# A change to a kernel

A Trainium2 kernel in raw Bass. Each change is traced through the code before it is run; then its result is given, and at the end why.

## The inputs

From the reference program:

~~~python
D_MODEL = 1024
BATCH = 1
SEQ = 512
DEPTH = 2
CTX_LEN = 256
GRID_W = 64
N_MIXERS = 2
N_HEADS = 8
HEAD_DIM = 64
V_DIM = 2 * HEAD_DIM
QK_WIDTH = N_HEADS * 2 * HEAD_DIM
V_WIDTH = N_HEADS * V_DIM
ROPE_THETA = 10000.0
ROPE_PAIRS = HEAD_DIM // 4
N_FOURIER_GROUPS = 4
FOURIER_GROUP = D_MODEL // N_FOURIER_GROUPS
D_FF = 2816
N_MOD = 9
Q_BLOCK = 128
EPS = 1e-6
N_ATTN_LAYERS = (DEPTH + N_MIXERS - 1) // N_MIXERS
N_FOURIER_LAYERS = DEPTH // N_MIXERS
DEPTH_2 = 1
NSA_HEADS = 8
NSA_KV_HEADS = 2
NSA_GROUP = NSA_HEADS // NSA_KV_HEADS
SWA_HEADS = 8
SWA_KV_HEADS = 2
SWA_GROUP = SWA_HEADS // SWA_KV_HEADS
NSA_WIDTH = NSA_HEADS * HEAD_DIM
SWA_WIDTH = SWA_HEADS * HEAD_DIM
NSA_KV_WIDTH = NSA_KV_HEADS * HEAD_DIM
SWA_KV_WIDTH = SWA_KV_HEADS * HEAD_DIM
CMP_LEN = 32
CMP_STRIDE = 16
CMP_HIDDEN = 256
SLC_LEN = 64
SLC_TOPK = 8
NSA_WINDOW = 256
SLC_QUERY_CHUNK = 64
SWA_WINDOW = 128
BAND_BLOCK = 128
N_GROUPS = 4
EXPERTS_PER_GROUP = 8
EXPERT_TOPK = 2
EXPERT_FF = 256
def setup_inputs(seed=0):
    out = dict(first_inputs(seed))
    for name, value in second_inputs(seed + 1).items():
        if name != "x":
            out[name + "_2"] = value
    return out
def setup_inputs(seed=0):
    import zlib
    import numpy as np
    out = dict(_drawn_inputs(seed))
    spreads = {}
    factors = {'attn_q_g': 4.855,
     'attn_k_g': 4.042,
     'attn_lam_q1': 3.201,
     'attn_lam_k1': 3.914,
     'attn_lam_q2': 3.43,
     'attn_lam_k2': 5.482,
     'norm_mix_g_2': 4.053,
     'cmp_pos_k_2': 6.729,
     'b_group_2': 27.456,
     'b_expert_2': 20.81,
     'norm_final_g_2': 8.048,
     'cmp_pos_v_2': 5.382,
     'sinks_2': 8.0,
     'norm_ffn_g_2': 5.878}
    for name, (base, spread) in spreads.items():
        noise = np.random.default_rng([zlib.crc32(name.encode()), seed]).standard_normal(out[name].shape)
        drawn = base * np.exp(spread * noise) if base else spread * noise
        out[name] = jnp.asarray(drawn.astype(out[name].dtype))
    for name, factor in factors.items():
        out[name] = (out[name] * factor).astype(out[name].dtype)
    return out
~~~

## The kernel

This version passes the check below. Parts that the changes do not touch are left out, as marked.

~~~python
from collections import namedtuple
from contextlib import ExitStack
import numpy as np
import concourse.bass as bass
from concourse import mybir
F32 = mybir.dt.float32
F32R = mybir.dt.float32r
ALU = mybir.AluOpType
ACT = mybir.ActivationFunctionType
AX_X = mybir.AxisListType.X
ds = bass.ds
P = 128
D = 1024
KD = D // P
NX = 512
NY = 256
NT = NX + NY
# ... lines 18 to 22 left out
CMP_BLOCKS = NX // CMP_STRIDE - CMP_LEN // CMP_STRIDE + 1
# ... lines 24 to 31 left out
HEADS = 8
HD = 64
KT = NT // P
LAMBDA_INIT = 0.2
SLOTS = 3
SLOT = 2 * KD * P
# ... lines 38 to 40 left out
        self.sem = ctx.enter_context(nc.semaphore(name))
        self.at = 0
class Ring:
    def __init__(self, ctx, nc):
        self.buf = ctx.enter_context(nc.sbuf_tensor("weights", [P, SLOTS, SLOT], F32))
# ... lines 46 to 65 left out
def build(nc, io, ctx):
    def sb(name, shape, at=ctx, dtype=F32):
# ... lines 68 to 71 left out
    ring_at = nc.sbuf_base - SLOTS * SLOT * 4
    ps = ctx.enter_context(nc.psum_tensor("ps", [P, 8, 512], F32))
# ... lines 74 to 78 left out
    mod_gain = [sb(f"mod_gain{i}", [P, 3, KD, 2 - i]) for i in range(2)]
# ... lines 80 to 91 left out
    gains2 = sb("gains2", [P, 3, KD, 1])
# ... lines 93 to 98 left out
    kc_sb = sb("kc", [P, CMP_BLOCKS])
    vc_sb = sb("vc", [CMP_BLOCKS, 2, HD])
# ... lines 101 to 110 left out
    def placed(name, at, shape, dtype=F32):
        return nc.alloc_sbuf_tensor_at(name, shape, dtype, offset=area + at)[:]
# ... lines 113 to 128 left out
    hbuf = h = big = work = rope = mod_w = cond_row = None
    def stage_buffers(tag, which=("big", "work"), own=None):
        nonlocal hbuf, h, big, work, rope, mod_w, cond_row
        own = ExitStack() if own is None else own
        if "big" in which:
            big = sb("big" + tag, [P, 16 * D], own)
            rope = sb("rope" + tag, [P, 4, NX], own)
        if "work" not in which:
            return own
        hbuf = sb("hbuf" + tag, [P, KD * NT], own)
        h = hbuf[:].rearrange("p (k n) -> p k n", k=KD)
        work = sb("work" + tag, [P, 12 * NT], own)
        mod_w = [work[:, b * 3 * D:(b + 1) * 3 * D].rearrange("p (a k) -> p a k", a=3) for b in range(2)]
        cond_row = work[:, 6 * D:8 * D].rearrange("p (c k) -> p c k", c=2)
        return own
    loaded = count("inputs_loaded")
    tables = count("tables_landed")
    proj_done = [count(f"head_product{s}") for s in range(2)]
    raw_done = [count(f"head_copied{s}") for s in range(2)]
# ... lines 148 to 166 left out
    slab_done = [count(f"slab_product{s}") for s in range(2)]
# ... lines 168 to 193 left out
    fm = {n: count(("mixer_" if n[:3] == "wo_" else "first_") + n) for n in ("scaled", "in_high", "in_low", "w_high",
        "w_low", "product", "evacuated", "head_summed", "head_swapped", "rows_rooted", "rows_ready", "head_turned",
        "head_cos", "head_ready", "head_step", "tables_ready", "v_high", "v_low", "v_product",
        "v_evacuated", "lambda_exp", "scores", "top", "exp", "differences", "turned",
        "turned_copied", "values_done", "out_copied", "out_squared", "out_summed", "out_root", "out_spread",
        "out_normed", "out_high", "out_low", "wo_high", "wo_low", "wo_product", "wo_added",
# ... lines 200 to 205 stand in the diff
        scalar.wait_ge(nm["summed"].sem, i + (nm["summed"].at + 1))
# ... lines 207 to 224 left out
    def keep_busy(pe, n, bank=4):
# ... lines 226 to 270 left out
    def steps_done(eng):
        eng.wait_ge(dve_chain.sem, dve_chain.at)
    def prefetch(sync, first, used):
        for s, src in first:
            sync.wait_ge(ring.used[s], used[s])
            sync.dma_start(ring.buf[:, s, 0:src.shape[1]], src).then_inc(ring.landed[s], 16)
    def first_gu(name, i):
        return [(s, io[name + "_gu"][i, s]) for s in range(2)]
    def open_counts(eng, counts):
        for c in counts:
            eng.sem_inc(c.sem, 1)
# ... lines 282 to 301 left out
        at = ds(tile, n)
# ... lines 303 to 323 left out
    def opening(nxt, scratch, homes, w_high, h_high, h_low, gain, shift):
# ... lines 325 to 342 left out
        opened = {"pe": turn_done + proj_done + slab_done,
                  "vector": hidden_low + act_done + added + mod_used + [mod_summed],
                  "scalar": raw_done + exp_done + turn_ev}
        for counts in opened.values():
# ... lines 347 to 357 left out
        def first_slab(sync, s):
            src = nxt[s][1]
            sync.dma_start(ring.buf[:, s, 0:src.shape[1]], src).then_inc(ring.landed[s], 16)
# ... lines 361 to 434 left out
        def scalar_part(scalar):
# ... lines 436 to 438 left out
            def high(c, k):
# ... lines 440 to 481 left out
        def vector_part(vector):
# ... lines 483 to 503 left out
            def low(c, k):
# ... lines 505 to 526 left out
            vector.reciprocal(inverse[:, 1, 0:NT // P], inverse[:, 0, 0:NT // P]).then_inc(nm["rooted"].sem, 1)
# ... lines 528 to 541 left out
        tables.at = 32
        mod_landed[0].at, mod_landed[1].at = 32, 48
        silu_done.at = 1
        loaded.at = 16
        small_landed.at = 32
        return Opening(order, sync_part, sums, before_step, before_second, scalar_part, vector_part)
    def split_ahead(eng, phases, split, item, before=None, early=False, pause=None):
# ... lines 549 to 580 left out
    def feed_forward(name, i, cols, gain, shift, gate, nxt, mod=None, opened=None, table=None):
        nonlocal mod_w, cond_row
        tag = f"_{name}_{i}"
        own = ExitStack()
        h_high, h_low = (sb(f"h_{p}{tag}", [P, KD, cols], own, F32R) for p in ("high", "low"))
# ... lines 586 to 590 left out
        a_high, a_low = (sb(f"hidden_{p}{tag}", [P, cuts[0], cols], own, F32R) for p in ("high", "low"))
        hidden_at = nc.sbuf_base - 2 * cuts[0] * cols * 4
        w_high, w_low = (sb(f"weights_{p}{tag}", [P, 2, SLOT], own, F32R) for p in ("high", "low"))
# ... lines 594 to 631 left out
        def sum_mod_turn(vector, b, u, first_u, part=sum_mod):
            n, before = MOD_TURN[mod][b], 3 * b
            c = 2 if first_u < both_until else 1
            sums = u * (per * c) + (m0 + (2 - c) * both_until * per + (before + n) * c)
            if part is sum_mod:
                sum_mod(vector, mod, b, u * per + (first_tile + before), n, u * 16 + (l0[b] + 16), sums, c)
            elif part is store_mod:
                store_mod(vector, mod, b, u * per + (first_tile + before), n, sums, c)
# ... lines 640 to 642 left out
        def gate_up(s, j, c):
# ... lines 644 to 652 stand in the diff
                    slab = w[i, ds(t * 2 + (slab0 + 2 + s), 1), :, left:right].rearrange("a p n -> (a p) n")
# ... lines 654 to 656 left out
                for j, ph in enumerate(phases):
                    kind, turns, n1, turn0 = ph[:4]
                    first = 0
                    if j == 0:
                        first = 1
                        load_slab(ph, 0, 0)
                        if table is not None:
                            sync.dma_start(table[0], table[1].rearrange("p k n -> p (k n)")).then_inc(tables.sem, 16)
                        if mod is not None:
                            sync.wait_ge(in_low.sem, j0 + KD * ns)
                            sync.dma_start(cond_row, io["cond"][:, 0:conds, :]).then_inc(small_landed.sem, 16)
                            sync.dma_start(bmod[:], io["b_mod"][mod]).then_inc(small_landed.sem, 16)
                            sync.dma_start(normg[:], io["norm_g"][mod]).then_inc(small_landed.sem, 16)
# ... lines 670 to 694 left out
            def _(pe):
# ... lines 696 to 705 left out
                def slab(ph, t, s, first):
# ... lines 707 to 749 left out
                    mm.then_inc(slab_done[s].sem, 1)
# ... lines 751 to 769 left out
                if ns == 1:
# ... lines 771 to 776 stand in the diff
                    scalar.wait_ge(slab_done[s].sem, t + (c0[s] + ph[2]))
                    scalar.activation(w_high[:, s, 0:n], ring.buf[:, s, 0:n], ACT.Copy).then_inc(high_done[s].sem, 1)
                def item(ph, t, s):
                    kind, turn0 = ph[0], ph[3]
                    if kind == "gate_up":
                        scalar.wait_ge(slab_done[s].sem, t + (c0[s] + ph[2] + 1))
# ... lines 783 to 812 left out
                                early_high(scalar, w_high, 1, k - 1, n0)
# ... lines 814 to 819 stand in the diff
                def split(ph, t, s):
                    n = ph[7][1] - ph[7][0]
                    vector.wait_ge(high_done[s].sem, t + (b0[s] + ph[2] + 1))
                    vector.tensor_tensor(w_low[:, s, 0:n], ring.buf[:, s, 0:n], w_high[:, s, 0:n].bitcast(F32),
                                         ALU.subtract).then_inc(ring.used[s], 1)
                def item(ph, t, s):
# ... lines 826 to 838 left out
                    else:
                        vector.wait_ge(slab_done[s].sem, t + (c0[s] + ph[2] + 1))
# ... lines 841 to 899 left out
        if mod is not None:
# ... lines 901 to 904 left out
        for s in range(2):
            ring.n[s] += slabs_of_slot
            high_done[s].at += slabs_of_slot
            slab_done[s].at += slabs_of_slot
# ... lines 909 to 914 stand in the diff
    def own_rows(c):
        return bones[:, c * HD:c * HD + 1].to_broadcast([P, NX])
    def advance(counts, n):
        for c in counts:
            c.at += n
    def first_mixer(nxt):
        gain, shift, gate = mod_gain[0][:, 1], chunk(0, 3), chunk(0, 5)
# ... lines 922 to 925 left out
        full = placed("first_h", 0, [P, KD, NT])
        rope = placed("rope_tables", 24 * K1, [P, 4, NX])
# ... lines 928 to 939 left out
        for name, at in homes.items():
# ... lines 941 to 960 left out
        UNITS = 4 * KT
# ... lines 962 to 971 left out
        def w_low(eng, i):
            s = i // 2 % 2
            eng.wait_ge(fm["w_high"].sem, i + 1)
            high, low = split[home_of[i]]
            if i == 3:
                eng.wait_ge(fm["w_low"].sem, 3)
            eng.tensor_tensor(low, ring.buf[:, s, i % 2 * T1:(i % 2 + 1) * T1], high.bitcast(F32), ALU.subtract)\
# ... lines 979 to 987 stand in the diff
                for i in range(2, 14):
                    s = i % 2
                    src = io["w_qk"][i] if i < 8 else io["w_v"][i - 8] if i < 12 else io["w_o"][i - 12]
                    if i < 10:
                        sync.wait_ge(fm["w_low"].sem, 2 * i - 2)
# ... lines 993 to 996 left out
            def _(pe):
                sum_squares(pe, NT)
                spread_roots(pe, NT)
                keep_busy(pe, 9)
                def weights(i):
                    pe.wait_ge(fm["w_low"].sem, i + 1)
# ... lines 1003 to 1019 left out
                def turn_head(i):
                    hd, which = i % HEADS, i // HEADS
                    pe.wait_ge(fm["rows_ready"].sem, 1 + which)
                    if i > 0:
                        pe.wait_ge(fm["head_ready"].sem, i)
# ... lines 1025 to 1065 left out
                for z in range(UNITS):
# ... lines 1067 to 1072 left out
                    else:
                        pe.wait_ge(fm["v_evacuated"].sem, z - 3)
# ... lines 1075 to 1083 left out
                    if z in BK:
# ... lines 1085 to 1090 stand in the diff
                    if last_use(i) is not None:
                        scalar.wait_ge(fm["product"].sem, last_use(i) + 1)
                    scalar.activation(split[home_of[i]][0], ring.buf[:, s, i % 2 * T1:(i % 2 + 1) * T1], ACT.Copy)\
                        .then_inc(fm["w_high"].sem, 1)
# ... lines 1095 to 1156 left out
                for z in range(UNITS):
                    scalar.wait_ge(fm["v_product"].sem, z + 1)
                    v, m = z // KT, z % KT
                    scalar.activation(V[:, m, v * 2 * P:(v + 1) * 2 * P], ps[:, z % 4, 0:2 * P], ACT.Copy)\
                        .then_inc(fm["v_evacuated"].sem, 1)
# ... lines 1162 to 1167 left out
                        v_split(2 + z // KT)
# ... lines 1169 to 1174 stand in the diff
                    hd, which = i % HEADS, i // HEADS
                    T = (Q, K)[which]
                    gpsimd.wait_ge(fm["head_swapped"].sem, i + 1)
                    gpsimd.tensor_tensor(T[:, hd, 0:NX], T[:, hd, 0:NX], rope[:, which, :], ALU.mult)\
                        .then_inc(fm["head_cos"].sem, 1)
            @block.vector
            def _(vector):
# ... lines 1182 to 1212 left out
                def finish_head(i):
# ... lines 1214 to 1216 left out
                    if i > 0:
                        vector.wait_ge(fm["head_ready"].sem, i)
# ... lines 1219 to 1230 left out
                    vector.tensor_tensor(T[:, hd, 0:NX], part, ps[:, 7, :], ALU.mult).then_inc(fm["head_ready"].sem, 1)
# ... lines 1232 to 1272 left out
                vector.wait_ge(fm["head_ready"].sem, 2 * HEADS)
# ... lines 1274 to 1278 left out
        sc = ps[:, 0:4, :].rearrange("p (c b) n -> p c (b n)", c=2)
# ... lines 1280 to 1288 stand in the diff
                    sync.dma_start(ring.buf[:, s, :], io["w_o"][i]).then_inc(ring.landed[s], 16)
# ... lines 1290 to 1295 stand in the diff
                        pe.wait_ge(fm["top"].sem, 2 * u)
# ... lines 1297 to 1350 left out
                def three(m, k):
# ... lines 1352 to 1357 left out
                    if k == KD - 1:
                        mm.then_inc(fm["wo_product"].sem, 1)
# ... lines 1360 to 1373 left out
                pe.wait_ge(fm["wo_added"].sem, 6)
# ... lines 1375 to 1380 stand in the diff
                    if q == 0 and hd > 1:
                        scalar.wait_ge(fm["values_done"].sem, hd - 1)
                    scalar.activation(aT[hd % 2][:, :, q * P:(q + 1) * P], tp[:, 0:NT].rearrange("p (m n) -> p m n", m=KT),
# ... lines 1384 to 1389 left out
                def wo_split(s):
                    scalar.wait_ge(ring.landed[s % 2], 16 * (n1[s % 2] + s // 2 + 1))
                    if s >= 2:
                        scalar.wait_ge(fm["wo_product"].sem, 2 * (s - 2) + 2)
# ... lines 1394 to 1418 left out
                for m in range(KD):
                    if m == KD - 1:
                        scalar.activation(warm[:, 0:1], eps[:], ACT.Sqrt)
                    scalar.wait_ge(fm["wo_added"].sem, m + 1)
# ... lines 1423 to 1428 stand in the diff
                def wo_split(s):
# ... lines 1430 to 1432 left out
                def residual(m):
                    vector.wait_ge(fm["wo_product"].sem, m + 1)
# ... lines 1435 to 1497 left out
                residual(6)
# ... lines 1499 to 1504 stand in the diff
        for name, n in (("wo_high", 4), ("wo_low", 4), ("wo_product", KD), ("wo_added", KD)):
            fm[name].at += n
    feature_table = ring.buf[:, 2, 0:D]
    def fourier_mixer(nxt):
        gain, shift, gate = mod_gain[1][:, 1], chunk(1, 3), chunk(1, 5)
# ... lines 1510 to 1512 left out
        Y_high, Y_low = (placed(f"fourier_{p}", at * K1, [P, groups, TT, C], F32R) for p, at in (("high", 0), ("low", 32)))
        full = placed("fourier_input", 48 * K1, [P, KD, NX])
        cd_high, cd_low = (placed(f"dft_feature_{p}", at * K1, [P, 2, C], F32R) for p, at in (("high", 64), ("low", 68)))
        cn = placed("dft_token", 88 * K1, [P, 2 * TT, NX])
        cn_high, cn_low = (placed(f"dft_token_{p}", at * K1, [P, 2 * TT, NX], F32R) for p, at in (("high", 72), ("low", 88)))
        h_high, h_low = (placed(f"fourier_h_{p}", at * K1, [P, KD, NX], F32R) for p, at in (("high", 104), ("low", 120)))
        F_high, F_low = (placed(f"fourier_out_{p}", at * K1, [P, KD, NX], F32R) for p, at in (("high", 104), ("low", 120)))
        w_high = [nc.alloc_sbuf_tensor_at("fourier_w_high0", [P, SLOT], F32R, offset=ring_at + 2 * SLOT * 4)[:]] + \
            [placed(f"fourier_w_high{n}", 16 * (n - 1) * K1, [P, SLOT], F32R) for n in (1, 2, 3)]
        w_low = [placed("fourier_w_low0", 64 * K1, [P, SLOT], F32R)] + \
            [placed(f"fourier_w_low{n}", (16 * n - 8) * K1, [P, SLOT], F32R) for n in (1, 2, 3)]
        names = (scaled, in_high, in_low, nm["early_high"], nm["early_low"], proj_done[0], raw_done[0], raw_done[1],
                 fm["wo_high"], fm["wo_low"], fm["wo_product"], fm["wo_added"])
# ... lines 1526 to 1534 stand in the diff
                    sync.wait_ge(ring.used[n % 2], n0[n % 2] + 1)
                    sync.dma_start(ring.buf[:, n % 2, :], io["w_f"][n]).then_inc(ring.landed[n % 2], 16)
                prefetch(sync, nxt, [n + 2 for n in n0])
            @block.tensor
            def _(pe):
# ... lines 1540 to 1547 left out
                for u in range(units):
# ... lines 1549 to 1552 left out
                    if u >= 6:
                        pe.wait_ge(low.sem, b0 + u - 5)
# ... lines 1555 to 1559 left out
                for m in range(KD):
                    g, half = m // 2, m % 2 * P
                    pe.wait_ge(low.sem, b0 + max(TT * (g + 1), units + m - 5))
# ... lines 1563 to 1568 left out
                def out(m, k):
# ... lines 1570 to 1573 left out
                    if k == KD - 1:
                        mm.then_inc(fm["wo_product"].sem, 1)
                for n in range(4):
                    pe.wait_ge(fm["wo_low"].sem, k0 + n + 1)
                    pe.sem_inc(ring.used[n % 2], 1)
                    if n == 0:
                        pe.wait_ge(low.sem, b0 + units + 6)
                        for k in range(KD):
                            pe.wait_ge(low.sem, b0 + units + k + 1)
# ... lines 1583 to 1589 left out
                            out(m, k)
# ... lines 1591 to 1596 stand in the diff
                        .then_inc(in_high.sem, 1)
                def evacuate(i):
                    scalar.wait_ge(product.sem, p0 + i + 1)
                    bank = ps[:, i % 6, :]
                    if i < units:
                        scalar.activation(Y_high[:, i // TT, i % TT, :], bank, ACT.Copy).then_inc(high.sem, 1)
                    else:
                        scalar.activation(F_high[:, i - units, :], bank, ACT.Copy).then_inc(high.sem, 1)
# ... lines 1605 to 1611 left out
                scalar.activation(cd_high.rearrange("p k n -> p (k n)"), feature_table, ACT.Copy).then_inc(nm["early_high"].sem, 1)
# ... lines 1613 to 1629 left out
                for m in range(KD):
# ... lines 1631 to 1634 left out
                    scalar.wait_ge(fm["wo_added"].sem, r0 + m + 1)
# ... lines 1636 to 1641 stand in the diff
                    .then_inc(nm["early_low"].sem, 1)
# ... lines 1643 to 1648 left out
            def _(vector):
# ... lines 1650 to 1657 left out
                def evacuate(i):
                    vector.wait_ge(high.sem, a0 + i + 1)
                    bank = ps[:, i % 6, :]
                    if i < units:
                        at = (slice(None), i // TT, i % TT, slice(None))
                        vector.tensor_tensor(Y_low[at], bank, Y_high[at].bitcast(F32), ALU.subtract).then_inc(low.sem, 1)
                    else:
                        k = i - units
                        vector.tensor_tensor(F_low[:, k, :], bank, F_high[:, k, :].bitcast(F32), ALU.subtract).then_inc(low.sem, 1)
# ... lines 1667 to 1670 left out
                def residual(m):
                    vector.wait_ge(fm["wo_product"].sem, o0 + m + 1)
# ... lines 1673 to 1700 left out
        squares_taken()
# ... lines 1702 to 1707 stand in the diff
        TT, LP, NB, K1 = NX // P, CMP_LEN // 2, CMP_BLOCKS, 1024
        phases = [("queries", 2, 0, F[:, 0:8], HD ** -0.5, ACT.Copy), ("keys", 2, 2, F[:, 8:16], 1.0, ACT.Copy),
                  ("gates", 4, 4, G, 1.0, ACT.Sigmoid)]
        turns = 8
        h_high, h_low = split_h
        w_high, w_low = split_w
        w = io["w_in"]
        raw = ring.buf[:].rearrange("p s n -> p (s n)")[:, 0:KD * 3 * P].rearrange("p (k n) -> p k n", k=KD)
        v_low = nc.alloc_sbuf_tensor_at("value_w_low", [P, KD, 3 * P], F32R, offset=ring_at)[:]
        v_parts = [(0, 5, nc.alloc_sbuf_tensor_at("value_w_high0", [P, 5, 3 * P], F32R, offset=ring_at + 2 * SLOT * 4)[:]),
# ... lines 1718 to 1722 left out
        spare = ring.buf[:, 1, SLOT // 2:]
# ... lines 1724 to 1727 left out
        n0 = list(ring.n)
        norm_names = (scaled, in_high, in_low)
# ... lines 1730 to 1738 stand in the diff
                sync.dma_start(dist, io["dist"]).then_inc(tables.sem, 16)
                with sync.Fori(0, turns - 1) as t:
# ... lines 1741 to 1744 left out
                def hidden_weights(v):
                    sync.wait_ge(proj_done[v].sem, p0[v] + 2 * turns)
# ... lines 1747 to 1753 left out
                sync.wait_ge(proj_done[0].sem, p0[0] + 2 * turns + 7)
                prefetch(sync, nxt, [n + turns for n in n0])
            @block.tensor
            def _(pe):
# ... lines 1758 to 1760 left out
                def slab(t, s, first):
                    if not first:
                        pe.wait_ge(ring.used[s], t + (n0[s] + 1))
                    pe.wait_ge(raw_done[s].sem, t * 2 + r0[s])
                    def three(j, k):
# ... lines 1766 to 1770 left out
                        if k == KD - 1:
                            mm.then_inc(proj_done[s].sem, 1)
# ... lines 1773 to 1788 left out
                def hidden(v):
# ... lines 1790 to 1794 left out
                    mm.then_inc(proj_done[0].sem, 1)
                def values(m):
# ... lines 1797 to 1803 left out
                    mm.then_inc(proj_done[0].sem, 1)
# ... lines 1805 to 1814 left out
                for s in range(2):
                    pe.wait_ge(raw_done[s].sem, r0[s] + 2 * turns)
                pe.wait_ge(dve_chain.sem, y0 + 2)
                values(0)
                pe.wait_ge(raw_done[0].sem, r0[0] + 2 * turns + 2)
# ... lines 1820 to 1832 left out
                mm.then_inc(proj_done[0].sem, 1)
                values(2)
# ... lines 1835 to 1840 stand in the diff
                    scalar.activation(w_high[:, s, :], ring.buf[:, s, :], ACT.Copy).then_inc(high_done[s].sem, 1)
                def item(ph, t, s):
                    _, _, n1, dst, scale, func = ph
                    for j in range(2):
                        scalar.wait_ge(proj_done[s].sem, t * 2 + (p0[s] + 2 * n1 + j + 1))
                        scalar.sem_inc(room_act.sem, 1)
                        scalar.activation(dst[:, ds(t * 4 + (2 * s + j), 1), :].rearrange("p a n -> p (a n)"),
                                          ps[:, 2 * s + j, :], func, scale=scale).then_inc(raw_done[s].sem, 1)
# ... lines 1849 to 1860 left out
                def value_rows(m, product):
                    scalar.wait_ge(proj_done[0].sem, n + product)
                    scalar.activation(V2[:, m, :], ps[:, m, 0:3 * P], ACT.Copy).then_inc(raw_done[0].sem, 1)
# ... lines 1864 to 1868 left out
                for a, b, high in v_parts:
                    scalar.activation(high, raw[:, a:b, :], ACT.Copy).then_inc(high_done[0].sem, 1)
                for v in range(2):
                    scalar.wait_ge(proj_done[0].sem, n + v + 1)
                    scalar.activation(hid[0:2 * NB, v, :], ps[0:2 * NB, 5 + v, 0:CMP_HIDDEN], ACT.Silu)\
                        .then_inc(raw_done[0].sem, 1)
# ... lines 1875 to 1880 left out
                scalar.wait_ge(proj_done[0].sem, n + 5)
                scalar.activation(kcT, ps[:, 5, 0:NB], ACT.Copy).then_inc(raw_done[0].sem, 1)
                scalar.activation(vc, ps[0:NB, 6, 0:2 * HD].rearrange("p (g n) -> p g n", g=2), ACT.Copy).then_inc(raw_done[0].sem, 1)
                value_rows(2, 6)
                value_rows(3, 7)
                scalar.wait_ge(raw_done[0].sem, r + 8)
            @block.vector
            def _(vector):
# ... lines 1889 to 1905 left out
                for s in range(2):
                    vector.wait_ge(raw_done[s].sem, r0[s] + 8)
                for v in range(2):
                    for g in range(2):
                        for a in range(2):
                            half = slice(a * HD, (a + 1) * HD)
                            for e in range(2):
                                rows = F[half, 11 + 2 * v + g, e * CMP_STRIDE:e * CMP_STRIDE + NB * CMP_STRIDE]
# ... lines 1914 to 1919 left out
                for i, (a, b, high) in enumerate(v_parts):
                    vector.wait_ge(high_done[0].sem, b0[0] + turns + i + 1)
# ... lines 1922 to 1927 stand in the diff
                gpsimd.wait_ge(turn_done[0].sem, u0 + 1)
                make_alibi(gpsimd, F, 0)
# ... lines 1930 to 1936 left out
        advance(proj_done, 2 * turns)
        advance(raw_done, 2 * turns)
# ... lines 1939 to 1943 left out
        proj_done[0].at += 7
        raw_done[0].at += 8
        turn_done[0].at += 3
# ... lines 1947 to 1952 stand in the diff
        return CMP_BLOCKS if br == 0 else (min(q, BACK[br]) + 1) * P
    def alibi(F, t, b, br):
        spare = rope[:].rearrange("p a n -> p (a n)")[:, 12 * P:]
        odd = F[:, 11:16, :].rearrange("p k n -> p (k n)")
        near = hbuf[:, KD * NX:] if t % 2 else odd
# ... lines 1958 to 1981 left out
    def slab_low(eng, i, w_high, w_low, h0):
        s = i % 2
        eng.wait_ge(fm["wo_high"].sem, h0 + i + 1)
        eng.tensor_tensor(w_low[s], ring.buf[:, s, :], w_high[s].bitcast(F32), ALU.subtract)\
            .then_inc(fm["wo_low"].sem, 1)
    def branches(block, F, V2, kcT, vc, Oab, O_high, O_low, w_high, w_low):
        TT = NX // P
        UNITS = TT * TT
# ... lines 1990 to 2000 left out
        for u in range(UNITS):
            q = u % TT
            blocks = [(br, a) for br in (3, 1, 2) for a in range(width(br, q) // P)]
            own = [blocks[i:i + 2] for i in range(0, len(blocks), 2)]
# ... lines 2005 to 2008 left out
        for u in range(UNITS):
# ... lines 2010 to 2012 left out
        def probs(q, b, br):
            return work[:, where[q, b, br]:where[q, b, br] + width(br, q)]
# ... lines 2015 to 2019 left out
        def landing(c):
# ... lines 2021 to 2028 stand in the diff
                    pe.wait_ge(bm["scores_read"].sem, 8 * u)
                for br, b in ((1, 0), (1, 1), (2, 0), (2, 1), (3, 0), (0, 1), (0, 0), (3, 1)):
# ... lines 2031 to 2033 left out
                    key = kcT[half[b], :] if br == 0 else F[half[b], 7 + br, (q + 1) * P - width(br, q):(q + 1) * P]
                    pe.matmul(score_bank(q, b, br), F[half[b], t + (4 if br == 3 else 0), tok], key, start=True, stop=True)\
# ... lines 2036 to 2050 left out
            def weigh(c):
# ... lines 2052 to 2058 left out
                for br, a in blks:
                    own = [j for d in of_unit[u] for j in chunks[d][1] if (j[0] == 3) == (br == 3)]
# ... lines 2061 to 2072 left out
            for u in range(UNITS):
                if u + 2 < UNITS:
# ... lines 2075 to 2079 left out
                    if c > of_unit[u][0]:
                        weigh(c - 1)
# ... lines 2082 to 2087 stand in the diff
                gpsimd.wait_ge(bm["weighted"].sem, 4 * u + 4)
                for br in (3, 0, 1, 2):
# ... lines 2090 to 2093 left out
                if u in (3, 7):
# ... lines 2095 to 2100 stand in the diff
                vector.wait_ge(c.sem, c.at)
            def bias(u):
# ... lines 2103 to 2106 left out
                for b, br, s0, s1 in ((0, 1, 1, 0), (1, 1, 0, 1), (1, 2, 0, 3), (1, 0, 0, 3), (0, 2, 4, 0), (0, 0, 4, 0),
# ... lines 2108 to 2111 left out
                    d = alibi(F, t, b, br)
# ... lines 2113 to 2145 left out
            for u in range(UNITS):
                if u + 2 < UNITS:
                    bias(u + 2)
                copy(of_unit[u][2:4])
                if u + 1 < UNITS:
                    weights(u + 1)
                copy(of_unit[u][4:])
                if u == UNITS - 3:
                    output_low(0)
                if u == UNITS - 2:
                    slab_low(vector, 0, w_high, w_low, h0)
            for t in range(1, TT):
# ... lines 2158 to 2163 stand in the diff
                scalar.wait_ge(bm["biased"].sem, 3 * u + 3)
# ... lines 2165 to 2169 left out
            def output(u):
                t, q = u // TT, u % TT
                scalar.wait_ge(bm["values"].sem, u + 1)
                scalar.activation(Oab[:, t:2 * TT:TT, q * P:(q + 1) * P],
                                  ps[:, 5, 0:2 * P].rearrange("p (o n) -> p o n", o=2), ACT.Copy)\
                    .then_inc(bm["out_copied"].sem, 1)
            def output_high(t):
                scalar.wait_ge(bm["out_copied"].sem, TT * t + TT)
                for k in (t, t + TT):
                    scalar.activation(O_high[:, k, :], Oab[:, k, :], ACT.Copy).then_inc(in_high.sem, 1)
# ... lines 2180 to 2210 left out
    def merge_and_route(block, G, O_high, O_low, U_high, U_low, w_high, w_low):
# ... lines 2212 to 2216 left out
        wr, rb, rev, base, slot_no, before, slot_table = (dst for dst, _, _ in router_tables())
# ... lines 2218 to 2241 left out
        placed = part(NA * P).rearrange("p (c n) -> p c n", c=NA)
# ... lines 2243 to 2257 left out
        if True:
            @block.sync
            def _(sync):
                for i in range(2, 8):
                    sync.wait_ge(fm["wo_product"].sem, o0 + 2 * i - 2)
                    sync.dma_start(ring.buf[:, i % 2, :], io["w_ab"][i] if i < 4 else io["w_o2"][i - 4]).then_inc(ring.landed[i % 2], 16)
# ... lines 2264 to 2271 left out
                sync.wait_ge(fm["wo_product"].sem, o0 + 2 * KD)
# ... lines 2273 to 2282 left out
            def _(vector):
                def U_parts(m):
                    vector.wait_ge(in_high.sem, g0 + KD + m + 1)
                    vector.tensor_tensor(U_low[:, m, :], full[m % 2], U_high[:, m, :].bitcast(F32), ALU.subtract).then_inc(in_low.sem, 1)
                slab_low(vector, 1, w_high, w_low, h0)
                for m in range(KD):
                    vector.wait_ge(fm["wo_product"].sem, o0 + m + 1)
# ... lines 2290 to 2303 left out
                for m in range(KD):
                    if m % 2 == 0 and m < 6:
                        slab_low(vector, m // 2 + 5, w_high, w_low, h0)
                    vector.wait_ge(fm["wo_product"].sem, o0 + KD + m + 1)
# ... lines 2308 to 2313 left out
                def over(a, n):
                    return a.unsqueeze(2).to_broadcast([P, TT, n])
# ... lines 2316 to 2326 left out
                vector.wait_ge(proj_done[0].sem, p0 + 1)
# ... lines 2328 to 2398 left out
            def _(scalar):
                slab_high(scalar, 1, w_high, h0, n0)
                for m in range(KD):
# ... lines 2402 to 2404 left out
                    scalar.activation(U_high[:, m, :], full[m % 2], ACT.Copy).then_inc(in_high.sem, 1)
# ... lines 2406 to 2426 left out
            def _(pe):
                def choose(k):
# ... lines 2429 to 2432 left out
                    if k == KD - 1:
                        mm.then_inc(proj_done[0].sem, 1)
# ... lines 2435 to 2447 left out
                for m in range(KD):
# ... lines 2449 to 2456 left out
                    mm.then_inc(fm["wo_product"].sem, 1)
                for m in range(KD):
# ... lines 2459 to 2466 left out
                    mm.then_inc(fm["wo_product"].sem, 1)
# ... lines 2468 to 2529 left out
    def experts(block):
# ... lines 2531 to 2706 left out
    def combine(block):
# ... lines 2708 to 2761 left out
    def two(w, a=0):
# ... lines 2763 to 2800 stand in the diff
    w = w.reshape(k // P, P, m // P // per, per, P)
    return np.ascontiguousarray(w.transpose(2, 1, 3, 0, 4)).reshape(m // P // per, P, per * k)
def columns(v):
    v = v.reshape(v.shape[:-1] + (-1, P))
# ... lines 2805 to 2829 left out
    af, at = 2 * np.pi * (np.outer(f, f) % W) / W, 2 * np.pi * (np.outer(t, t) % NX) / NX
# ... lines 2831 to 2905 left out
    arrays, io = {}, {}
    for name, a in layouts({k: np.asarray(v) for k, v in inputs.items()}).items():
        arrays[f"in_{name}"] = np.ascontiguousarray(a)
        io[name] = nc.dram_tensor(f"in_{name}", a.shape, F32, kind="ExternalInput").ap()
    for name, rows in (("token_rows", NX), ("pair_rows", 2 * NX)):
        io[name] = nc.dram_tensor(name, (rows, D), F32, kind="Internal").ap()
# ... lines 2912 to 2915 left out
~~~

## The check

Each version is built for the chip and then run in the instruction-level simulator with its race detector on. The run must end, and the outputs must be finite and agree with the reference within bounds. A version can fail by a data race, a semaphore race, a deadlock, NaN or inf, wrong values, a read of memory that it has not written, or a refusal by the build. The simulator fills memory that was never written with NaN and refuses most reads of bytes that still belong to an earlier tile.

## Change 1, to the kernel above

~~~diff
--- before.py
+++ after.py
@@ -200,6 +200,12 @@
         "column", "column_step")}
     nm = {n: count("norm_" + n) for n in ("squared", "summed", "sums", "rooted", "spread", "early_high",
                                           "early_low")}
+    ended = []
+    def follows(eng, prior):
+        for c, n in prior:
+            eng.wait_ge(c.sem, n)
+    def ends_with(*counts):
+        ended[:] = [(c, c.at) for c in counts]
     def clear_squares(vector, cols):
         vector.memset(square_sum[:, 0:cols], 0.0).then_inc(nm["summed"].sem, 1)
     def square_tile(scalar, i, x, cols):
@@ -644,9 +650,11 @@
             return ps[:, 3 * s + j, :] if c == 0 else ps[:, 3 * s + 2, j * NY:(j + 1) * NY]
         def down(s, c):
             return ps[:, 3 * s + 2, :] if ns == 1 else ps[:, 3 * s + c, 0:streams[c][1]]
-        with nc.Block() as block:
+        prior = list(ended)
+        if True:
             @block.sync
             def _(sync):
+                follows(sync, prior)
                 def load_slab(ph, t, s):
                     kind, turns, n1, turn0, tiles, w, slab0, (left, right) = ph
                     sync.wait_ge(ring.used[s], t + (n0[s] + n1 + 1))
@@ -771,6 +779,7 @@
                     keep_busy(pe, 9)
             @block.scalar
             def _(scalar):
+                follows(scalar, prior)
                 def split(ph, t, s):
                     n = ph[7][1] - ph[7][0]
                     scalar.wait_ge(ring.landed[s], t * 16 + 16 * (n0[s] + ph[2] + 1))
@@ -814,6 +823,7 @@
                 split_ahead(scalar, phases, split, item, before, True)
             @block.gpsimd
             def _(gpsimd):
+                follows(gpsimd, prior)
                 early_low(gpsimd, w_high, w_low)
             @block.vector
             def _(vector):
@@ -909,6 +919,7 @@
             added[s].at += len(cuts) * dturns * ns
             for cs, n in ((silu_g, ns), (act_done, ns), (hidden_high, 1), (hidden_low, 1)):
                 cs[s].at += KF // 2 * n
+        ends_with(slab_done[1])
         own.close()
     def rows_of(i):
         return xy[:, :, i * P:(i + 1) * P]
@@ -979,9 +990,11 @@
                 .then_inc(fm["w_low"].sem, 1)
         def evacuated_before_key(t):
             return (6, 8)[t] if t < 2 else 7 + t
-        with nc.Block() as block:
+        prior = list(ended)
+        if True:
             @block.sync
             def _(sync):
+                follows(sync, prior)
                 for dst, name in ((bones[:], "bones"), (lamv[:], "lam"), (qkg[:], "qk_gain"),
                                   (subg[:, 0:1], "sub_gain"), (raw_tables, "rope"), (swapped_gain, "qk_gain_swapped")):
                     sync.dma_start(dst, io[name]).then_inc(tables.sem, 16)
@@ -1085,6 +1098,7 @@
                         turn_head(HEADS + BK[z])
             @block.scalar
             def _(scalar):
+                follows(scalar, prior)
                 def w_high(i):
                     s = i // 2 % 2
                     scalar.wait_ge(ring.landed[s], 16 * (n0[s] + i // 4 + 1))
@@ -1169,6 +1183,7 @@
                 scalar.activation(lamt[:, 2:4], lamt[:, 0:2], ACT.Exp).then_inc(fm["lambda_exp"].sem, 1)
             @block.gpsimd
             def _(gpsimd):
+                follows(gpsimd, prior)
                 for i in range(3):
                     w_low(gpsimd, i)
                 for i in range(2 * HEADS):
@@ -1280,9 +1295,12 @@
         tp = ps[:, 4:6, :].rearrange("p b n -> p (b n)")
         out_squares, out_roots = ps[:, 7, 0:tiles], total[:, 1, :]
         n1 = list(ring.n)
-        with nc.Block() as block:
+        ended[:] = [(fm["v_evacuated"], UNITS), (fm["head_ready"], 2 * HEADS)]
+        prior = list(ended)
+        if True:
             @block.sync
             def _(sync):
+                follows(sync, prior)
                 for i in range(2, 4):
                     s = i % 2
                     sync.wait_ge(ring.used[s], n1[s] + 1)
@@ -1290,6 +1308,7 @@
                 prefetch(sync, nxt, [n + 2 for n in n1])
             @block.tensor
             def _(pe):
+                follows(pe, prior)
                 def scores(u):
                     hd, q = u // QT, u % QT
                     if u > 0:
@@ -1375,6 +1394,7 @@
                 keep_busy(pe, 9)
             @block.scalar
             def _(scalar):
+                follows(scalar, prior)
                 def evacuate(u):
                     hd, q = u // QT, u % QT
                     scalar.wait_ge(fm["turned"].sem, u + 1)
@@ -1423,6 +1443,7 @@
                     square_tile(scalar, m, xy[:, m, 0:NX], NX)
             @block.vector
             def _(vector):
+                follows(vector, prior)
                 def output(hd):
                     vector.wait_ge(fm["values_done"].sem, hd + 1)
                     vector.tensor_copy(O[:, hd, :], ps[:, 6, :]).then_inc(fm["out_copied"].sem, 1)
@@ -1499,6 +1520,7 @@
                 add_square(vector, 6, NX)
                 residual(7)
                 vector.wait_ge(fm["wo_added"].sem, KD)
+        ended[:] = [(fm["wo_product"], KD)]
         squares_taken()
         for s in range(2):
             ring.n[s] += 2
@@ -1526,9 +1548,11 @@
         z0, g0, j0, e0, l0, p0, a0, b0, h0, k0, o0, r0 = (c.at for c in names)
         t0, n0 = tables.at, list(ring.n)
         product, high, low = proj_done[0], raw_done[0], raw_done[1]
-        with nc.Block() as block:
+        prior = list(ended)
+        if True:
             @block.sync
             def _(sync):
+                follows(sync, prior)
                 sync.dma_start(gains2[:], io["gains2"]).then_inc(tables.sem, 16)
                 sync.dma_start(cn, io["dft_token"].rearrange("p c t n -> p (c t) n")).then_inc(tables.sem, 16)
                 for n in range(2, 4):
@@ -1591,6 +1615,7 @@
                 keep_busy(pe, 9)
             @block.scalar
             def _(scalar):
+                follows(scalar, prior)
                 def input_high(k):
                     scalar.wait_ge(scaled.sem, z0 + k + 1)
                     scalar.activation(h_high[:, k, :], full[:, k, :], ACT.Identity, bias=shift[:, k, 0:1])\
@@ -1636,6 +1661,7 @@
                     square_tile(scalar, m, xy[:, m, 0:NX], NX)
             @block.gpsimd
             def _(gpsimd):
+                follows(gpsimd, prior)
                 gpsimd.wait_ge(nm["early_high"].sem, e0 + 1)
                 gpsimd.tensor_tensor(cd_low.rearrange("p k n -> p (k n)"), feature_table,
                                      cd_high.rearrange("p k n -> p (k n)").bitcast(F32), ALU.subtract)\
@@ -1702,6 +1728,7 @@
         tables.at += 32
         for c, n in zip(names, (KD, KD, KD, 5, 5, units + KD, units + KD, units + KD, 4, 4, KD, KD)):
             c.at += n
+        ends_with(fm["wo_product"])
         for n in range(2):
             ring.n[n] += 2
     def mixer_inputs(gain, F, G, full, split_h, split_w, V2, kcT, vc, nxt):
@@ -1730,9 +1757,11 @@
         z0, h0, j0 = (c.at for c in norm_names)
         l1 = nm["early_low"].at
         p0, b0, r0 = ([c.at for c in cs] for cs in (proj_done, high_done, raw_done))
-        with nc.Block() as block:
+        prior = list(ended)
+        if True:
             @block.sync
             def _(sync):
+                follows(sync, prior)
                 for dst, name in ((pos, "cmp_pos"), (w2, "cmp_w2"), (dist_c[:], "dist_cmp"), (slopes[:], "slopes"), (sinks[:], "sinks")):
                     sync.dma_start(dst, io[name]).then_inc(tables.sem, 16)
                 sync.wait_ge(nm["sums"].sem, s0 + 1)
@@ -1835,6 +1864,7 @@
                 values(3)
             @block.scalar
             def _(scalar):
+                follows(scalar, prior)
                 def split(ph, t, s):
                     scalar.wait_ge(ring.landed[s], t * 16 + 16 * (n0[s] + ph[2] + 1))
                     scalar.wait_ge(proj_done[s].sem, t * 2 + (p0[s] + 2 * ph[2]))
@@ -1922,6 +1952,7 @@
                     vector.tensor_tensor(v_low[:, a:b, :], raw[:, a:b, :], high.bitcast(F32), ALU.subtract).then_inc(dve_chain.sem, 1)
             @block.gpsimd
             def _(gpsimd):
+                follows(gpsimd, prior)
                 early_low(gpsimd, w_high, w_low)
                 gpsimd.wait_ge(tables.sem, t0 + 6 * 16)
                 gpsimd.wait_ge(t1_done[0].sem, k0 + 16)
@@ -1947,6 +1978,7 @@
         turn_ev[0].at += 3
         high_done[0].at += 2
         dve_chain.at += 2
+        ends_with(proj_done[0], raw_done[0])
     BRANCHES = (0, 1, 2, 3)
     BACK = {1: NX // P, 2: NSA_WINDOW // P, 3: SWA_WINDOW // P}
     def branch_width(br, q):
@@ -2021,8 +2053,10 @@
             return ring.buf[:, 2, (c % 4) * NX:(c % 4 + 1) * NX]
         def copied_chunk(eng, c):
             eng.wait_ge(bm["copied_act" if by_act[c] else "copied_vec"].sem, copied[c])
+        prior = list(ended)
         @block.tensor
         def _(pe):
+            follows(pe, prior)
             def scores(u):
                 t, q = u // TT, u % TT
                 if u > 0:
@@ -2082,6 +2116,7 @@
             weigh(len(chunks) - 1)
         @block.gpsimd
         def _(gpsimd):
+            follows(gpsimd, prior)
             make_alibi(gpsimd, F, 1)
             for u in range(UNITS):
                 q = u % TT
@@ -2095,6 +2130,7 @@
                     make_alibi(gpsimd, F, u // TT + 2)
         @block.vector
         def _(vector):
+            follows(vector, prior)
             def settled(ins, c):
                 ins.then_inc(c.sem, 1)
                 c.at += 1
@@ -2158,6 +2194,7 @@
                 output_low(t)
         @block.scalar
         def _(scalar):
+            follows(scalar, prior)
             def exponentials(u):
                 q = u % TT
                 st = stats[:, q]
@@ -2763,38 +2800,39 @@
         return [(s, w[a + s]) for s in range(2)]
     def chunk(i, j):
         return mods[i][:, j * KD:(j + 1) * KD, :]
-    feed_forward("ffn1", 0, NT, mod_gain[0][:, 0], chunk(0, 0), chunk(0, 2), two(io["w_qk"]), mod=0,
-                 opened=first_gu("ffn1", 0))
-    first_mixer(first_gu("ffn2", 0))
-    feed_forward("ffn2", 0, NX, mod_gain[0][:, 2], chunk(0, 6), chunk(0, 8), first_gu("ffn1", 1), mod=1)
-    feed_forward("ffn1", 1, NX, mod_gain[1][:, 0], chunk(1, 0), chunk(1, 2), two(io["w_f"]), table=(feature_table, io["dft_feature"]))
-    fourier_mixer(first_gu("ffn2", 1))
-    feed_forward("ffn2", 1, NX, mod_gain[1][:, 2], chunk(1, 6), chunk(1, 8), two(io["w_in"]))
-    own = stage_buffers("_2", ("big",))
-    F = big[:, 0:16 * NX].rearrange("p (k n) -> p k n", k=16)
-    G = big[:, 16 * NX:32 * NX].rearrange("p (k n) -> p k n", k=16)
-    V2 = rope[:].rearrange("p a n -> p (a n)")[:, 0:12 * P].rearrange("p (t n) -> p t n", t=4)
-    split_h = [placed(f"mixer_h_{p}", at * 1024, [P, KD, NX], F32R) for p, at in (("high", 72), ("low", 88))]
-    split_w = [placed(f"mixer_w_{p}", at * 1024, [P, 2, SLOT], F32R) for p, at in (("high", 104), ("low", 120))]
-    mixer_inputs(gains2[:, 0], F, G, G[:, 0:KD], split_h, split_w, V2, kc_sb[:], vc_sb[:], two(io["w_ab"]))
-    stage_buffers("_2", ("work",), own)
-    Oab = hbuf[:, 0:KD * NX].rearrange("p (k n) -> p k n", k=KD)
-    work_at = nc.sbuf_base - 12 * NT * 4
-    hbuf_at = work_at - KD * NT * 4
-    big_at = hbuf_at - (4 * NX + 16 * D) * 4
-    def over(name, at, shape):
-        return nc.alloc_sbuf_tensor_at(name, shape, F32R, offset=at)[:]
-    O_high = over("branch_out_high", big_at, [P, KD, NX])
-    O_low = over("branch_out_low", hbuf_at, [P, KD, NX])
-    U_high = over("merged_high", big_at + 4 * D * 4, [P, KD, NX])
-    U_low = over("merged_low", work_at, [P, KD, NX])
-    w_high = [placed("merge_w_high0", 136 * 1024, [P, SLOT], F32R), over("merge_w_high1", hbuf_at + KD * NX * 4, [P, SLOT])]
-    w_low = [nc.alloc_sbuf_tensor_at(f"merge_w_low{s}", [P, SLOT], F32R, offset=ring_at + s * SLOT * 4)[:] for s in range(2)]
     with nc.Block() as block:
-        branches(block, F, V2, kc_sb[:], vc_sb[:], Oab, O_high, O_low, w_high, w_low)
-        merge_and_route(block, G, O_high, O_low, U_high, U_low, w_high, w_low)
-        experts(block)
-        combine(block)
+        feed_forward("ffn1", 0, NT, mod_gain[0][:, 0], chunk(0, 0), chunk(0, 2), two(io["w_qk"]), mod=0,
+                     opened=first_gu("ffn1", 0))
+        first_mixer(first_gu("ffn2", 0))
+        feed_forward("ffn2", 0, NX, mod_gain[0][:, 2], chunk(0, 6), chunk(0, 8), first_gu("ffn1", 1), mod=1)
+        feed_forward("ffn1", 1, NX, mod_gain[1][:, 0], chunk(1, 0), chunk(1, 2), two(io["w_f"]), table=(feature_table, io["dft_feature"]))
+        fourier_mixer(first_gu("ffn2", 1))
+        feed_forward("ffn2", 1, NX, mod_gain[1][:, 2], chunk(1, 6), chunk(1, 8), two(io["w_in"]))
+        own = stage_buffers("_2", ("big",))
+        F = big[:, 0:16 * NX].rearrange("p (k n) -> p k n", k=16)
+        G = big[:, 16 * NX:32 * NX].rearrange("p (k n) -> p k n", k=16)
+        V2 = rope[:].rearrange("p a n -> p (a n)")[:, 0:12 * P].rearrange("p (t n) -> p t n", t=4)
+        split_h = [placed(f"mixer_h_{p}", at * 1024, [P, KD, NX], F32R) for p, at in (("high", 72), ("low", 88))]
+        split_w = [placed(f"mixer_w_{p}", at * 1024, [P, 2, SLOT], F32R) for p, at in (("high", 104), ("low", 120))]
+        mixer_inputs(gains2[:, 0], F, G, G[:, 0:KD], split_h, split_w, V2, kc_sb[:], vc_sb[:], two(io["w_ab"]))
+        stage_buffers("_2", ("work",), own)
+        Oab = hbuf[:, 0:KD * NX].rearrange("p (k n) -> p k n", k=KD)
+        work_at = nc.sbuf_base - 12 * NT * 4
+        hbuf_at = work_at - KD * NT * 4
+        big_at = hbuf_at - (4 * NX + 16 * D) * 4
+        def over(name, at, shape):
+            return nc.alloc_sbuf_tensor_at(name, shape, F32R, offset=at)[:]
+        O_high = over("branch_out_high", big_at, [P, KD, NX])
+        O_low = over("branch_out_low", hbuf_at, [P, KD, NX])
+        U_high = over("merged_high", big_at + 4 * D * 4, [P, KD, NX])
+        U_low = over("merged_low", work_at, [P, KD, NX])
+        w_high = [placed("merge_w_high0", 136 * 1024, [P, SLOT], F32R), over("merge_w_high1", hbuf_at + KD * NX * 4, [P, SLOT])]
+        w_low = [nc.alloc_sbuf_tensor_at(f"merge_w_low{s}", [P, SLOT], F32R, offset=ring_at + s * SLOT * 4)[:] for s in range(2)]
+        if True:
+            branches(block, F, V2, kc_sb[:], vc_sb[:], Oab, O_high, O_low, w_high, w_low)
+            merge_and_route(block, G, O_high, O_low, U_high, U_low, w_high, w_low)
+            experts(block)
+            combine(block)
     own.close()
 def slabs(w, per):
     k, m = w.shape
~~~

### Trace

1. Hunks, in order.
 - `ended`, `follows`, `ends_with`: new host-side helpers. `follows` emits `wait_ge` on existing counts.
 - `feed_forward`: its `nc.Block` becomes `if True`. Sync, scalar and gpsimd get `follows(prior)`; tensor and vector do not. It closes with `ends_with(slab_done[1])`.
 - `first_mixer`, part 1: the same treatment. Part 2 has `ended` = `v_evacuated` 24 and `head_ready` 16, and sync, tensor, scalar and vector follow. It then sets `wo_product` 8.
 - `fourier_mixer`: sync, scalar and gpsimd follow; it ends with `wo_product`.
 - `mixer_inputs`: the same three follow; it ends with `proj_done[0]`, `raw_done[0]`.
 - `branches`: tensor, gpsimd, vector and scalar follow.
 - The call sequence moves into one outer `nc.Block`. No new buffer, bank, operand or shape appears.

2. What goes away is the join of all engines between stages. Each pair of engines at each seam now needs a printed chain. Each engine's own stream keeps its issue order, since the Trainium skill's PSUM page gives strict FIFO for the ScalarE, VectorE and GpSimdE queues and program-order completion of matmuls on TensorE.

3. Are the target values reachable? In `feed_forward`, `slab_done[s].at += slabs_of_slot` runs before `ends_with(slab_done[1])`. `opened` pre-increments `slab_done` by 1, and the code waits `slab_done[s] >= t + c0 + n1` for reuse but `+ 1` for a result. That fits only if `at` equals the real count, 1 at the start. So the target is the true final value.
 - `first_mixer`: `UNITS = 4 * KT = 24` scalar increments of `v_evacuated`, and 16 of `head_ready`. The vector already waits `2 * HEADS`. `wo_product` reaches KD = 8.
 - Fourier: `c.at += n` adds 8 to `wo_product`, giving 16, then `ends_with`.
 - `mixer_inputs`: `advance(proj_done, 16)`, `+= 7`, and `advance(raw_done, 16)`, `+= 8`. The tensor engine issues those 7 extra products (`value_rows(3, 7)`), and scalar itself waits `r + 8`. All are reachable, with no cycle: each wait names a count of the stage before.

4. Is `prior` captured rightly? `first_mixer` rebinds `prior` in one function. If the decorated bodies are traced where they stand, part 1 uses the old list. The passing last block runs `branches`, whose `settled` changes `c.at` while emitting, ahead of `merge_and_route`. That is consistent with tracing in place. `list(ended)` also copies the list.

5. Seam ffn to next stage. Can the vector start before the tensor engine has finished the ffn operands? The vector's last item waits `slab_done[s] >= t + (c0[s] + ph[2] + 1)` for each slot, so its next-stage writes over `h_high` or `w_high` come after the last slab. Scalar, sync and gpsimd follow slot 1. Slot 0's last slab precedes slot 1's in tensor order if slabs alternate 0, 1; the final trip's tail is not printed, but the choice of slot 1 fits `range(2)`. Low splits by vector precede those products. For the vector against the tensor engine this closes on printed lines, apart from scratch used by the mod sums.

6. The mod sums in ffn1 layer 0: could a vector read of `mod_w` or `cond_row` outlast the final slab while `first_mixer`'s sync loads `raw_tables`? The placement of `raw_tables` and the last mod turn are in unprinted lines. It stays open, without evidence of overlap.

7. Does `keep_busy` after the last product read something that the next sync loads? `first_mixer` loads `bones`, `lamv`, `qkg` first. In `first_mixer` the tensor body calls `keep_busy(pe, 9)` with no printed wait for those loads, so it likely did not read them in the passing code. The operand is therefore likely another tensor. Bank 4 writes stay in tensor order.

8. Seam part 1 to part 2 of `first_mixer`. Scores write banks 0 to 3, which scalar read through `ps[:, z % 4]`; tensor waits `v_evacuated` 24. Bank 7 is read by the vector in `finish_head`; tensor and scalar wait `head_ready` 16. Q and K multiplications by gpsimd (`head_cos`) feed `finish_head`, so `head_ready` covers gpsimd. Sync's loads wait `ring.used`. Closed.

9. Seams after `wo_product`. `residual(7)` waits the last product on the vector, and scalar's square of tile 7 waits `wo_added`. Scalar's own F32R copies precede their product. The next ffn's `early_low` on gpsimd follows product 8 (16 after Fourier). Closed.

10. Semaphore ordering: `slab_done`, `proj_done` and `wo_product` are incremented only by tensor in the printed lines, `raw_done` and `v_evacuated` by scalar. `ring.used` changes engine between stages (gpsimd and vector in ffn, tensor in Fourier), but tensor's increment follows `wo_low`, which follows data that sync loaded after its own wait. No mixed producer meets one pending wait of sync on `ring.used` in Fourier.

11. Seam `mixer_inputs` to `branches`: gpsimd runs `make_alibi(gpsimd, F, 0)` late, after `turn_done[0]`. The waits on `proj_done[0]` and `raw_done[0]` do not cover gpsimd. The vector's `bias(0)` reads `alibi(F, t, b, br)` for t = 0, in `odd = F[:, 11:16]`. Does anything order it? Tables for t = 1, 2, 3 are made inside the same block as their readers, so a ready count likely exists already for `make_alibi`. Whether the wait in `bias` also covers t = 0 lies in left-out lines, as do the increments inside `make_alibi`. A shared routine that counts every table makes a wait at t = 0 natural; a wait only for t > 0 would leave a race.

12. Other memory at that seam: `work` and `hbuf` overlay `mixer_h` and `mixer_w`. Tensor's last read of them is covered by `proj_done[0]`, including `v_low` and `v_parts`. gpsimd's table t = 1 in `hbuf[:, KD * NX:]` follows both counts. `dist_c`, `slopes` and `sinks` landed before gpsimd's `tables` wait of 96; whether other engines wait there is unprinted.

13. Weighing. Every printed seam has a chain, the values are exact, and no cycle or new operand arises. The riskiest new access is the first `bias` read of the t = 0 alibi tables; only an existing ready count, not a printed line, could close it. The nearest printed closure, `follows(vector, prior)`, does not reach gpsimd. The failure, if there is one, would be a data race there or at `raw_tables`. The printed lines show no certain fault, so the forecast leans to a pass.

Verdict before the run: it passes the check (chance of passing: 62 in 100).

### Result

The version passed the check. It also gave the right result on a Trainium2 chip.

## Why change 1 passed

A near version failed with a data race:

~~~text
PsumBankConflict: PSUM bank conflict (core 0): PE WRITE(ps) and the earlier Activation READ(ps) both use PSUM bank 0, partitions 0-31, and nothing orders them: the earlier instruction is Activation instruction #277 and engine PE is only synchronized with Activation instructions through #276.
Prior Instruction I-5923 : ACT Activation wait:S[first_v_product]>=21 out=[dt.float32@V_4246_set+2816:[[6144, 128], [1, 256]]] in=[dt.float32@ps_set:[[4096, 128], [1, 256]], 0, 1, 0] func=ActivationFunctionType.Copy  update:S[first_v_evacuated]++1
[cut]
~~~

From that version to this one:

~~~diff
--- before.py
+++ after.py
@@ -1296,4 +1296,5 @@
         out_squares, out_roots = ps[:, 7, 0:tiles], total[:, 1, :]
         n1 = list(ring.n)
+        ended[:] = [(fm["v_evacuated"], UNITS), (fm["head_ready"], 2 * HEADS)]
         prior = list(ended)
         if True:
@@ -1308,4 +1309,5 @@
             @block.tensor
             def _(pe):
+                follows(pe, prior)
                 def scores(u):
                     hd, q = u // QT, u % QT
@@ -1442,4 +1444,5 @@
             @block.vector
             def _(vector):
+                follows(vector, prior)
                 def output(hd):
                     vector.wait_ge(fm["values_done"].sem, hd + 1)
@@ -1518,4 +1521,5 @@
                 residual(7)
                 vector.wait_ge(fm["wo_added"].sem, KD)
+        ended[:] = [(fm["wo_product"], KD)]
         squares_taken()
         for s in range(2):
@@ -1725,4 +1729,5 @@
         for c, n in zip(names, (KD, KD, KD, 5, 5, units + KD, units + KD, units + KD, 4, 4, KD, KD)):
             c.at += n
+        ends_with(fm["wo_product"])
         for n in range(2):
             ring.n[n] += 2
@@ -1974,4 +1979,5 @@
         high_done[0].at += 2
         dve_chain.at += 2
+        ends_with(proj_done[0], raw_done[0])
     BRANCHES = (0, 1, 2, 3)
     BACK = {1: NX // P, 2: NSA_WINDOW // P, 3: SWA_WINDOW // P}
@@ -2048,6 +2054,8 @@
         def copied_chunk(eng, c):
             eng.wait_ge(bm["copied_act" if by_act[c] else "copied_vec"].sem, copied[c])
+        prior = list(ended)
         @block.tensor
         def _(pe):
+            follows(pe, prior)
             def scores(u):
                 t, q = u // TT, u % TT
@@ -2109,4 +2117,5 @@
         @block.gpsimd
         def _(gpsimd):
+            follows(gpsimd, prior)
             make_alibi(gpsimd, F, 1)
             for u in range(UNITS):
@@ -2122,4 +2131,5 @@
         @block.vector
         def _(vector):
+            follows(vector, prior)
             def settled(ins, c):
                 ins.then_inc(c.sem, 1)
@@ -2185,4 +2195,5 @@
         @block.scalar
         def _(scalar):
+            follows(scalar, prior)
             def exponentials(u):
                 q = u % TT
~~~

With the per-stage `nc.Block` gone, one place that needs a new wait is between the two halves of `first_mixer`. The value loop drains with `ps[:, z % 4, 0:2 * P]`, and the score view is `sc = ps[:, 0:4, :]`, so both use banks 0 to 3. In the value loop the tensor engine waits only `fm["v_evacuated"].sem, z - 3`. At the last trip, z = 23, that is 20, which covers copies 0 to 19. Copies 20 to 23 read banks 0 to 3 and are uncovered.

The near version failed there. I-5923 waits `first_v_product>=21`, so it is z = 20, bank 20 % 4 = 0, and the PE write was ordered only through the Activation instruction before it. The lines that differ, `ended[:] = [(fm["v_evacuated"], UNITS), (fm["head_ready"], 2 * HEADS)]` and `follows(pe, prior)`, make the tensor engine wait for 24, all `UNITS` copies. The message does not print the writing instruction; the first score product is likely.

The deciding rule is the PSUM page's: two engines on one bank and quadrant at once raise an error and are not arbitrated, so a semaphore must order them. The message agrees. What each other added wait alone prevents is not run.

The trace in hindsight. The forecast was right. Step 8 decided it: "tensor waits `v_evacuated` 24", over banks 0 to 3, is the order the near version lacked.

Step 10 is false: "`raw_done` and `v_evacuated` by scalar". In Fourier `low = raw_done[1]`, and the vector engine increments it with `.then_inc(low.sem, 1)`.

Steps 6 and 11 rested on left-out lines. The pass settles that neither the `raw_tables` load nor the t = 0 alibi read is a race under the checker, without showing which line orders them. Step 5's alternation of slots and step 7's operand of `keep_busy` were partly guesses.

To carry over. When a block boundary between two stages is removed, compare the last count the next writer of each shared PSUM bank already waited for with the full number of drains; a rolling wait such as `z - 3` leaves the final drains uncovered.
